# A change to a kernel

A Trainium2 kernel in raw Bass. Each change is traced through the code before it is run; then its result is given, and at the end why.

## The inputs

From the reference program:

~~~python
D_MODEL = 2048
BATCH = 1
SEQ = 256
DEPTH = 1
DEC_BATCH = 8
DEC_SEQ = 8
PAST_LEN = 2048
PAGE_SIZE = 128
NORM_EPS = 1e-6
RWKV_HEAD_DIM = 64
RWKV_WIDTH = D_MODEL // 2
RWKV_HEADS = RWKV_WIDTH // RWKV_HEAD_DIM
W_LORA = 96
A_LORA = 96
G_LORA = 256
RWKV_PROJ = 3 * RWKV_WIDTH + W_LORA + A_LORA + G_LORA
RWKV_GN_EPS = 64e-5
V_DIM = 128
MLA_WIDTH = D_MODEL - RWKV_WIDTH
MLA_HEADS = MLA_WIDTH // V_DIM
Q_LORA = 512
KV_LORA = 256
NOPE_DIM = 128
ROPE_DIM = 64
ROPE_THETA = 10000.0
MLA_SCALE = (NOPE_DIM + ROPE_DIM) ** -0.5
Q_BLOCK = 128
IN_PROJ = RWKV_PROJ + Q_LORA + KV_LORA + ROPE_DIM
MIX_WIDTH = RWKV_WIDTH + MLA_WIDTH
MEM_TOKENS = 256
MEM_HEADS = 4
MEM_HEAD_DIM = 128
MEM_WIDTH = MEM_HEADS * MEM_HEAD_DIM
MEM_SCALE = MEM_HEAD_DIM ** -0.5
N_GROUPS = 4
EXPERTS_PER_GROUP = 8
N_EXPERTS = N_GROUPS * EXPERTS_PER_GROUP
TOP_K = 2
EXPERT_FF = 512
MOE_BLOCK = 128
kernel_name = "hymba_rwkv7_mla_hmoe_step"
F32 = jnp.float32
~~~

The reference program's inputs, by name, type and shape:

~~~text
x_prompt: float32 [1, 256, 2048]
x_sample: float32 [8, 8, 2048]
mem_prompt: float32 [1, 256, 2048]
cache_kv_latent: float32 [1, 160, 128, 256]
cache_k_rope: float32 [1, 160, 128, 64]
cache_mem_k: float32 [1, 8, 256, 4, 128]
cache_mem_v: float32 [1, 8, 256, 4, 128]
state_rwkv: float32 [1, 8, 16, 64, 64]
state_rwkv_shift: float32 [1, 8, 3520]
page_table: int32 [8, 16]
ln_mix_g: float32 [1, 2048]
w_in: float32 [1, 2048, 4352]
rwkv_mu: float32 [1, 3520]
rwkv_w0: float32 [1, 1024]
rwkv_w_w2: float32 [1, 96, 1024]
rwkv_a0: float32 [1, 1024]
rwkv_w_a2: float32 [1, 96, 1024]
rwkv_w_g2: float32 [1, 256, 1024]
rwkv_k_k: float32 [1, 1024]
rwkv_k_a: float32 [1, 1024]
rwkv_r_k: float32 [1, 16, 64]
rwkv_gn_g: float32 [1, 1024]
rwkv_gn_b: float32 [1, 1024]
mla_q_norm_g: float32 [1, 512]
mla_w_qb: float32 [1, 512, 1536]
mla_kv_norm_g: float32 [1, 256]
mla_w_kvb: float32 [1, 256, 2048]
w_out: float32 [1, 2048, 2048]
ln_mem_g: float32 [1, 2048]
mem_norm_g: float32 [1, 2048]
w_mq: float32 [1, 2048, 512]
w_mk: float32 [1, 2048, 512]
w_mv: float32 [1, 2048, 512]
w_mo: float32 [1, 512, 2048]
ln_moe_g: float32 [1, 2048]
w_router_c: float32 [1, 2048, 4]
b_router_c: float32 [1, 4]
w_router_f: float32 [1, 2048, 32]
b_router_f: float32 [1, 32]
w_gate: float32 [1, 32, 2048, 512]
w_up: float32 [1, 32, 2048, 512]
w_down: float32 [1, 32, 512, 2048]
final_norm_g: float32 [2048]
~~~

## The kernel

This version passes the check below. Parts that the changes do not touch are left out, as marked.

~~~python
import math
from contextlib import ExitStack
import concourse.bass as bass
import numpy as np
from concourse import mybir
F32 = mybir.dt.float32
I32 = mybir.dt.int32
ALU = mybir.AluOpType
ACT = mybir.ActivationFunctionType
AX = mybir.AxisListType
D = 2048
DT = D // 128
SEQ, NB, ND = 256, 8, 8
TILE = (128, 128, NB * ND)
T = sum(TILE)
# ... lines 16 to 27 left out
NE = NG * EG
FF = 512
SL = 64
# ... lines 31 to 56 left out
        at, n = TABLE_AT[name]
# ... lines 58 to 75 left out
    same = p % 32 // ND == q // ND
# ... lines 77 to 94 left out
class Shared:
    def __init__(self):
        self.finished = []
    def semaphore(self, nc, name):
        self.finished.append(nc.alloc_semaphore(name))
        return self.finished[-1]
# ... lines 101 to 108 left out
        at, n = VECTOR_AT[name]
        return self.vectors[:, at:at + n]
    def table(self, name):
        at, n = TABLE_AT[name]
# ... lines 113 to 122 left out
def front_and_project(nc, d, S, outs):
    total = len(IN_TILES)
    MIXED = [s for s, (t, _, _) in enumerate(IN_TILES) if t < 28]
    with ExitStack() as ctx:
        sem = lambda n: S.semaphore(nc, "in_" + n)
        sb = lambda n, s, t=F32: ctx.enter_context(nc.sbuf_tensor(n, s, t))
        ps = lambda n: ctx.enter_context(nc.psum_tensor(n, [128, 512], F32))
        wh0 = sb("w_in_high0", [128, DT, 128], FR); x_ss = sb("x_ss", [128, 3]); x_root = sb("x_root", [128, 3]); x_inv = sb("x_inv", [128, 3])
        one_mu = sb("one_mu", [128, 28]); ends = sb("mix_ends", [128, 2, 9, 14]); one_ka = sb("one_ka", [128, HP]); neg_kk = sb("neg_kk", [128, HP])
        with nc.sbuf_tensor("x_tokens", [128, 3, D], F32) as x, nc.sbuf_tensor("vector_rows", [128, 2, 128], F32) as rows, nc.sbuf_tensor("prev_rows", [8, RPROJ], F32) as prev_rows:
# ... lines 133 to 137 left out
        last = S.st_out[0:126, 0:256]
# ... lines 139 to 144 left out
        sq, nrm, root = part(0, T), part(1, T), part(2, T)
# ... lines 146 to 160 left out
        squares = [S.xh[:, :, :].rearrange("p t n -> p (t n)")[:, D * e:D * e + D] for e in (0, 1, 0)]
# ... lines 162 to 526 left out
CHAIN = [(1, 0), (2, 3), (4, 5), (6, 7)] + [(0, 0)] * 5
# ... lines 528 to 532 left out
    both = lambda m, q, e: [((m, q, h), e) for h in range(2)]
# ... lines 534 to 544 left out
        first, second = CHAIN[c]
# ... lines 546 to 569 left out
def rwkv_heads(nc, d, S, outs, sb):
    with ExitStack() as ctx:
        sem = lambda n: S.semaphore(nc, n)
        ident = S.ident
        X_W, SOLVE_W, TMP_W = 5120, HP * 576, 3840
        names = [("cum", FULL), ("epos", HP * 336), ("bb", FULL), ("tmp", TMP_W), ("einv", FULL), ("X", X_W), ("solve", SOLVE_W), ("st_in", 2048), ("extra", 512)]
        at = {n: sum(w for _, w in names[:i]) for i, (n, _) in enumerate(names)}
        S.arena = sb("rw_arena", [128, sum(w for _, w in names)])
        S.at_X, S.at_solve = at["X"], at["solve"]
# ... lines 579 to 595 left out
        rows = {n: x[:, 0:2048].rearrange("p (m n) -> p m n", n=128) for n, x in tok.items()}
# ... lines 597 to 605 left out
        S.nn = flat("X", 0, 4096).rearrange("p (c j n) -> p c j n", c=NCH, j=HP)
        assert at["epos"] == at["cum"] + FULL and HP * 336 >= 2560 and at["tmp"] == at["bb"] + FULL and FULL + 1536 == 4096
        S.y = y = S.al
# ... lines 609 to 614 left out
        bank = [ctx.enter_context(nc.psum_tensor(f"hb{i}", [128, 512], F32)) for i in range(8)]
# ... lines 616 to 618 left out
        B = lambda n: bank[AT[n] % 8]
# ... lines 620 to 641 left out
        with nc.Block() as block:
# ... lines 643 to 708 left out
            def _(pe):
# ... lines 710 to 953 left out
                for c in range(HP + 1):
                    first, second = CHAIN[c]
# ... lines 956 to 982 left out
            def _(act):
# ... lines 984 to 1048 left out
                def squares(p):
# ... lines 1050 to 1079 left out
            def _(dve):
# ... lines 1081 to 1093 left out
                def evict(n):
# ... lines 1095 to 1100 left out
                    src, halves = B(n)[:, :], lambda x: S.table(x).rearrange("p (z t) -> p z t", z=2).unsqueeze(1).to_broadcast([128, 8, 2, CH])
# ... lines 1102 to 1188 left out
                def invert(p):
                    empty_of(dve, "A", ("gs", p))
                    dve.reciprocal(inv_g[p], inv_g[p]).then_inc(g_inverted, 1)
# ... lines 1192 to 1207 left out
                for c in range(HP + 1):
                    first, second = CHAIN[c]
# ... lines 1210 to 1232 left out
def mla_project(nc, d, S, outs):
    with ExitStack() as ctx:
        sb = lambda n, s, t=F32: ctx.enter_context(nc.sbuf_tensor(n, s, t))
        ps = lambda n, s=(128, 512): ctx.enter_context(nc.psum_tensor(n, list(s), F32))
        sem = lambda n: S.semaphore(nc, n)
# ... lines 1238 to 1242 left out
        squares = S.q_lat[:, 0, 0:6, :]
        bank = [ps(f"p_proj{i}") for i in range(4)]; p_rot = [ps("p_rot0"), ps("p_rot1")]; p_tok = [ps("p_tok0"), ps("p_tok1")]
        qb_in = [sem("qb_in_first"), sem("qb_in_rest")]; kvb_in = sem("kvb_in")
        produced = sem("q_produced"); copied = [sem("q_copied_v"), sem("q_copied_a")]; gained = sem("q_gained"); squared = sem("feature_squared"); sums_made = sem("feature_sums_made"); summed = sem("feature_summed"); rooted = sem("feature_rooted")
        inverted = sem("feature_inverted"); turned_by = sem("rope_scaled"); key_steps = sem("key_steps"); latents = sem("latents_made")
# ... lines 1248 to 1258 left out
        at = {output: k for k, output in enumerate(outputs)}
# ... lines 1260 to 1441 left out
def mla_prompt(nc, d, S):
    with ExitStack() as ctx:
        sb = lambda n, s, t=F32: ctx.enter_context(nc.sbuf_tensor(n, s, t))
        ps = lambda n, s=(128, 1024): ctx.enter_context(nc.psum_tensor(n, list(s), F32))
        sem = lambda n: S.semaphore(nc, n)
# ... lines 1447 to 1453 left out
        with nc.Block() as block:
            @block.sync
            def _(sp):
                sp.wait_ge(q_apart, 2)
                for a in range(4):
                    rows = slice(32 * a, 32 * a + 32)
# ... lines 1460 to 1462 left out
                for a in range(4):
                    rows = slice(32 * a, 32 * a + 32)
# ... lines 1465 to 1468 left out
            def _(pool):
# ... lines 1470 to 1472 left out
                last_row = pool.to_reg(NPHYS * 8 - 1)
# ... lines 1474 to 1554 left out
            def _(act):
                def exponentials(g):
# ... lines 1557 to 1560 left out
                    for x in range(4):
                        act.activation(prob[:, g % 2, x, 0:w], score[:, g % 2, x, 0:w], ACT.Exp, bias=stat[:, 1, g, x:x + 1], scale=MLA_SCALE,
                                       accum_out=stat[:, 2, g, x:x + 1]).then_inc(exped, 1)
# ... lines 1564 to 1572 left out
NBUF = 3
NCB = (KVL + ROPE) // 32
def page_buffers(nc, S, sb):
    S.lat = [sb(f"lat{i}", [128, NPG, KVL]) for i in range(NBUF)]; S.rope = [sb(f"rope{i}", [128, NPG, ROPE]) for i in range(NBUF)]
    S.key_turned = S.semaphore(nc, "k_turned")
    S.lat_in = [S.semaphore(nc, f"lat_in{i}") for i in range(NBUF)]; S.rope_in = [S.semaphore(nc, f"rope_in{i}") for i in range(NBUF)]
def first_keys(S, c):
    home, at = (S.lat[NBUF - 1], 512 * c) if c < 8 else (S.rope[NBUF - 1], 512 * (c - 8))
# ... lines 1581 to 1584 left out
def gather_pages(pool, d, S, b, last_row):
    for cache, dst, signal in ((d['cache_kv_latent'][0], S.lat, S.lat_in), (d['cache_k_rope'][0], S.rope, S.rope_in)):
        pool.indirect_dma_start(out=dst[b % NBUF][:, :, :].rearrange("p k n -> p (k n)"), out_offset=None, in_=cache.rearrange("i (r k) n -> (i r) (k n)", r=8),
                                in_offset=bass.IndirectOffsetOnAxis(ap=S.page_rows[:, b:b + 1], axis=0), bounds_check=last_row, oob_is_err=False).then_inc(signal[b % NBUF], 16)
def mla_sample(nc, d, S):
    with ExitStack() as ctx:
        sb = lambda n, s, t=F32: ctx.enter_context(nc.sbuf_tensor(n, s, t))
        ps = lambda n, s=(128, 512): ctx.enter_context(nc.psum_tensor(n, list(s), F32))
        sem = lambda n: S.semaphore(nc, n)
# ... lines 1594 to 1603 left out
        with nc.Block() as block:
# ... lines 1605 to 1609 left out
            def _(pool):
                last_row = pool.to_reg(NPHYS * 8 - 1)
# ... lines 1612 to 1766 left out
def heads_out(nc, d, S):
    w = d['w_out'][0].rearrange("(t p) n -> p t n", p=128)
    with ExitStack() as ctx:
        sem = lambda n: S.semaphore(nc, "ho_" + n)
        sb = lambda n, s, t=F32: ctx.enter_context(nc.sbuf_tensor("ho_" + n, s, t))
        ps = lambda n: ctx.enter_context(nc.psum_tensor("ho_" + n, [128, 512], F32))
# ... lines 1773 to 1856 left out
def memory_in(nc, d, S, outs):
# ... lines 1858 to 1860 left out
    with ExitStack() as ctx:
        sb = lambda n, s, t=F32: ctx.enter_context(nc.sbuf_tensor(n, s, t))
        sem = lambda n: S.semaphore(nc, "mi_" + n)
# ... lines 1864 to 1868 left out
        squares = spare[:, D:D + 4 * T]; total, part = squares[:, 0:2 * T], squares[:, 2 * T:4 * T]
        mem_k = spare[:, D + 4 * T:D + 4 * T + 1024].rearrange("p (i n) -> p i n", i=2); x_root, x_inv = (spare[:, D + 4 * T + 1024 + T * i:D + 4 * T + 1024 + T * i + T] for i in range(2))
        mem_ss = sb("mem_ss", [128, 2, 2]); mem_sum = sb("mem_sum", [128, 2]); mem_root = sb("mem_root", [128, 2]); mem_inv = sb("mem_inv", [128, 2])
        bank = [ctx.enter_context(nc.psum_tensor(f"mi_bank{i}", [128, 512], F32)) for i in range(8)]
# ... lines 1873 to 2069 left out
def memory_attend(nc, d, S):
    with ExitStack() as ctx:
        sb = lambda n, s, t=F32: ctx.enter_context(nc.sbuf_tensor(n, s, t))
        ps = lambda n, s=(128, 1024): ctx.enter_context(nc.psum_tensor(n, list(s), F32))
        sem = lambda n: S.semaphore(nc, n)
# ... lines 2075 to 2081 left out
        S.wmo_in = [sem(f"wmo_in{i}") for i in range(4)]
# ... lines 2083 to 2235 left out
STILLS = (10, 21)
RING = NE - len(STILLS)
HALF = NE // 2
def load_still(sp, d, S, g, k):
    before = sum(n for _, _, n in S.still_parts[g][:k])
    at, first, n = S.still_parts[g][k]
    sp.dma_start(at[:, FF * first:FF * first + FF * n], w_granule(d, 4 + g % 2, STILLS[g // 2])[:, FF * before:FF * before + FF * n]).then_inc(S.still_in[g], 16)
def still_tile(S, g, t):
    for at, first, n in S.still_parts[g]:
# ... lines 2245 to 2247 left out
def memory_out_and_route(nc, d, S):
    T = S.T
    with ExitStack() as ctx:
        sb = lambda n, s, t=F32: ctx.enter_context(nc.sbuf_tensor(n, s, t))
        ps = lambda n, s=(128, 512): ctx.enter_context(nc.psum_tensor(n, list(s), F32))
        sem = lambda n: S.semaphore(nc, n)
        w_out = [out_weights(S), sb("w_mo", [128, MEMH, D // 2])]
        w_router, bias, xT, ident = S.w_router, S.router_bias, S.xT, S.ident
        x2 = [S.w[4][:, 0:D], S.w[4][:, D:2 * D], S.w[5][:, 0:D]]; gains = S.w[5][:, D:2 * D]
        w_gained = sb("w_router_gained", [128, DT, NG + NE]); logitsT = sb("logits_T", [NG + NE, T])
        squares = S.tables_sb[:, TABLE_AT["centre"][0] + MEMH * T:TABLE_AT["centre"][0] + MEMH * T + 3 * 512].rearrange("p (i n) -> p i n", i=3); ss = sb("x2_ss", [128, 3, 4]); ssum = sb("x2_ssum", [128, 3]); root = sb("x2_root", [128, 3]); inv = sb("x2_inv", [128, 3]); early_root = sb("early_root", [128, 1])
# ... lines 2259 to 2267 left out
        sel = sb("sel", [128, 3, NE])
        valid = sb("valid", [128, 3])
        before = S.tables_sb[:, TABLE_W - 128:TABLE_W]
# ... lines 2271 to 2286 left out
        with nc.Block() as block:
# ... lines 2288 to 2314 left out
            def _(pool):
# ... lines 2316 to 2349 left out
                for i in range(3):
                    pool.tensor_scalar(S.row_of[:, i, :, 0], sel[:, i, :], 0.0, token[:, i:i + 1], ALU.mult, ALU.add).then_inc(rows_made, 1)
            @block.tensor
            def _(pe):
# ... lines 2354 to 2389 left out
                for i, n in enumerate(TILE):
                    for ii in range(i):
                        pe.matmul(p_pos[:, 32 * i:32 * i + 32], ones, sel[:, ii, :], start=(ii == 0), stop=False)
                    mm = pe.matmul(p_pos[:, 32 * i:32 * i + 32], before[:, :], sel[:, i, :], start=(i == 0), stop=True)
                mm.then_inc(positions, 1)
                for i in range(3):
                    mm = pe.matmul(p_count[:, 0:NE], ones, sel[:, i, :], start=(i == 0), stop=(i == 2))
                mm.then_inc(counted, 1)
                unread(p_turn[4], 1)
            @block.scalar
            def _(act):
# ... lines 2401 to 2407 left out
                def square_rows(use):
# ... lines 2409 to 2413 left out
                    act.activation(squares[0:n, i, :], p_turn[use % 5][0:n, :], ACT.Square, accum_out=ss[0:n, i, q:q + 1]).then_inc(turn_squared, 1)
# ... lines 2415 to 2422 left out
                act.activation(root[:, :], ssum[:, :], ACT.Sqrt, bias=S.eps[:, :], scale=1.0 / D).then_inc(rooted, 1)
# ... lines 2424 to 2426 left out
                act.wait_ge(inverted, 1)
                for i, n in enumerate(TILE):
# ... lines 2429 to 2432 left out
                    act.activation(S.h3[0:n, i, :, :], S.h3[0:n, i, :, :], ACT.Copy, scale=inv[0:n, i:i + 1]).then_inc(h3_scaled, 1)
            @block.vector
            def _(dve):
# ... lines 2436 to 2443 left out
                dve.tensor_tensor(w_gained[:, :, :], w_router[:, :, :], S.vec("ln_moe").unsqueeze(2).to_broadcast([128, DT, NG + NE]), ALU.mult).then_inc(gained, 1)
# ... lines 2445 to 2457 left out
                dve.tensor_reduce(ssum[:, :], ss[:, :, :], AX.X, ALU.add).then_inc(summed, 1)
                dve.wait_ge(rooted, 1)
                dve.reciprocal(inv[:, :], root[:, :]).then_inc(inverted, 1)
                dve.wait_ge(inverted, 1)
# ... lines 2462 to 2488 left out
                dve.tensor_tensor(sel[:, :, :].rearrange("p a (g e) -> p a g e", g=NG), hot4, spread(hot), ALU.mult).then_inc(sel_ready, 1)
# ... lines 2490 to 2505 left out
                step(dve.scalar_tensor_tensor(S.pos_of[:, :, 0:NE], p_pos[:, 0:96].rearrange("p (a e) -> p a e", a=3), 1.0, sel[:, :, :], ALU.add, ALU.mult))
# ... lines 2507 to 2509 left out
def experts(nc, d, S, outs, ident):
    with ExitStack() as ctx:
        sb = lambda n, s, t=F32: ctx.enter_context(nc.sbuf_tensor(n, s, t))
        ps = lambda n, s=(128, 512): ctx.enter_context(nc.psum_tensor(n, list(s), F32))
        sem = lambda n: S.semaphore(nc, n)
        sel = sb("slot_sel", [128, 3, 2 * SL]); rowf = sb("rowf", [128, 1]); weight = sb("slot_weight", [128, 1]); row = sb("row", [128, 1], I32)
        xg = sb("xg", [128, 8, 128])
        xgT = sb("xgT", [128, 8, 2, SL])
        act_g = sb("act_g", [128, FF // 2]); hid = sb("hid", [128, FF // 2])
        hidT = sb("hidT", [128, 2, 2, SL])
        y = sb("y_slots", [128, D // 2])
        w_still = sb("w_still", [128, 5 * FF])
        p_xg = ps("p_xg", (128, 1024)); p_xgT = ps("p_xgT", (128, 1024)); p_g = ps("p_g"); p_u = ps("p_u"); p_y = ps("p_y", (128, 1024))
        w = S.w
        w_free = [sem(f"w_free{g}") for g in range(6)]
        w_in = S.w_in
        sel_made = sem("sel_made"); gathered = [sem("gathered_first"), sem("gathered_last")]; rows_found = sem("rows_found")
        xg_v = sem("xg_v"); xg_a = sem("xg_a"); xgT_done = sem("xgT_done"); xgT_v = sem("xgT_v"); xgT_a = sem("xgT_a")
# ... lines 2528 to 2538 stand in the diff
            with eng.If(most < SL + 1):
                end(0)
            with eng.Else():
                with eng.Fori(1, SLOTS_MAX // SL) as r:
                    body(r)
                end(SLOTS_MAX // SL - 1)
            eng.nop()
        with nc.Block() as block:
            @block.sync
            def _(sp):
                def load(g, e, r, unused=0):
                    sp.wait_ge(w_free[g], NE * r + e - unused)
                    sp.dma_start(w[g][:, :], w_granule(d, g, e)).then_inc(w_in[g], 16)
                def body(r):
                    if not isinstance(r, int):
                        for g in range(6):
                            load(g, 0, r)
                    first = 1
                    for still in STILLS:
                        with sp.Fori(first, still) as e:
# ... lines 2559 to 2563 left out
                            load(g, still + 1, r, 1)
                        for g in range(4):
                            load(g, still + 1, r)
                        if isinstance(r, int) and first == 1:
                            most = largest(sp)
                        first = still + 2
# ... lines 2570 to 2577 stand in the diff
                S.still_parts[3].append((w_still, 0, 5))
                load_still(sp, d, S, 2, 2)
                load_still(sp, d, S, 3, 0)
                load_still(sp, d, S, 3, 1)
                def end(last):
# ... lines 2583 to 2600 stand in the diff
                def gather(b):
                    for i in range(3):
                        for h in range(2):
                            mm = pe.matmul(p_xg[SL * h:SL * h + SL, 512 * b:512 * b + 512], sel[:, i, SL * h:SL * h + SL],
                                           S.h3[:, i, 8 * h + 4 * b:8 * h + 4 * b + 4, :].rearrange("k t p -> k (t p)"),
                                           start=(i == 0), stop=(i == 2))
                    mm.then_inc(gathered[b], 1)
                def find_rows(k):
                    for i in range(3):
                        mm = pe.matmul(p_g[:, 256:260], sel[:, i, :], S.row_of[:, i, bass.ds(k, 1), :].rearrange("k e c -> k (e c)"),
                                       start=(i == 0), stop=(i == 2))
                    mm.then_inc(rows_found, 1)
                def turn_tokens(n):
                    pe.wait_ge(xg_v, n)
                    pe.wait_ge(xg_a, n)
                    for t in range(8):
                        mm = pe.transpose(p_xgT[:, 128 * t:128 * t + 128], xg[:, t, :], ident[:, :])
                    mm.then_inc(xgT_done, 1)
                def turn_hidden(n):
                    pe.wait_ge(hid_done, n)
# ... lines 2621 to 2630 stand in the diff
                            for h in range(2):
                                mm = pe.matmul(acc[SL * h:SL * h + SL, 0:FF // 2], xgT[:, t, g // 2, :], w[g][:, FF * t + FF // 2 * h:FF * t + FF // 2 * h + FF // 2],
                                               start=(g < 2 and t == 0), stop=(g >= 2 and t == 7))
                        mm.then_inc(w_free[g], 1)
                def down(g, r, e, skipped):
                    still = isinstance(e, int) and e in STILLS
                    kept = 2 * STILLS.index(e) + g if still else 0
# ... lines 2638 to 2641 left out
                    for j in range(2):
                        for b in range(2):
                            for h in range(2):
                                t = 4 * j + 2 * h + b
                                tile = still_tile(S, kept, t) if still else w[4 + g][:, 512 * t:512 * t + 512]
                                mm = pe.matmul(p_y[SL * h:SL * h + SL, 512 * b:512 * b + 512], hidT[:, j, g, :], tile,
                                               start=(g == 0 and j == 0), stop=(g == 1 and j == 1))
                    mm.then_inc(w_free[4 + g], 1)
                def body(r):
                    if isinstance(r, int):
                        pe.wait_ge(w_in[0], 16)
                        pe.matmul(p_y[:, 0:512], ident[:, :], w[0][:, 0:512], start=True, stop=True)
# ... lines 2654 to 2658 left out
                    def expert(e, skipped=0):
                        n = NE * r + e + 1
                        up(n)
# ... lines 2662 to 2671 left out
                    first = 0
                    for skipped, still in enumerate(STILLS):
                        with pe.Fori(first, still) as e:
                            expert(e, skipped)
                        expert(still)
                        if isinstance(r, int) and first == 0:
                            most = largest(pe)
                        first = still + 1
# ... lines 2680 to 2715 stand in the diff
                slot_shift = S.shift[:, 0:1]
                def select(k):
                    slots = S.slot_of[:, :].rearrange("p (q s) -> p q s", s=2)[:, bass.ds(k, SL), :].rearrange("p q s -> p (q s)")
                    for i in range(3):
                        ins = dve.tensor_scalar(sel[:, i, :], slots, slot_shift, S.pos_of[:, i, bass.ds(k, 1)], ALU.add, ALU.is_equal)
                    ins.then_inc(sel_made, 1)
                def copy_xg(n):
                    dve.wait_ge(gathered[0], n)
                    dve.tensor_copy(xg[:, 0:4, :].rearrange("p t q -> p (t q)"), p_xg[:, 0:512]).then_inc(xg_v, 1)
                def copy_rows(n):
                    dve.wait_ge(rows_found, n)
                    dve.tensor_scalar(rowf[:, :], p_g[:, 257:258], S.no_row[:, :], None, ALU.mult).then_inc(row_sum, 1)
                    dve.wait_ge(row_sum, 3 * n - 2)
                    dve.scalar_tensor_tensor(rowf[:, :], p_g[:, 256:257], S.row_base[:, :], rowf[:, :], ALU.add, ALU.subtract).then_inc(row_sum, 1)
                    dve.tensor_copy(weight[:, :], p_g[:, 258:259]).then_inc(row_sum, 1)
                def copy_xgT(n):
                    dve.wait_ge(xgT_done, n)
                    dve.tensor_copy(xgT[:, 0:4, :, :].rearrange("p t h s -> p (t h s)"), p_xgT[:, 0:512]).then_inc(xgT_v, 1)
                def hidden(n):
                    dve.wait_ge(y_free, n)
                    dve.wait_ge(row_sum, 3 * n)
                    dve.tensor_copy(row[:, :], rowf[:, :]).then_inc(row_made, 1)
                    dve.wait_ge(silu_done, n)
                    dve.scalar_tensor_tensor(hid[:, :].rearrange("s (k p) -> s p k", k=2), p_u[:, 0:FF // 2].rearrange("s (p k) -> s p k", k=2), weight[:, :],
                                             act_g[:, :].rearrange("s (p k) -> s p k", k=2), ALU.mult, ALU.mult).then_inc(hid_done, 1)
                def copy_hidT(n):
                    dve.wait_ge(hid_turned, n)
                    dve.tensor_copy(hidT[:, :, :, :].rearrange("p j h s -> p (j h s)"), p_xgT[:, 0:256]).then_inc(hidT_done, 1)
                def copy_y(n):
                    dve.wait_ge(w_free[5], n)
                    dve.tensor_copy(y[:, 0:512], p_y[:, 0:512]).then_inc(y_v, 1)
                def body(r):
                    if isinstance(r, int):
# ... lines 2749 to 2754 stand in the diff
                    copy_xg(NE * r + 1)
                    copy_rows(NE * r + 1)
                    copy_xgT(NE * r + 1)
                    def expert(e):
                        n = NE * r + e + 1
# ... lines 2760 to 2764 left out
                        copy_xgT(n + 1)
                        copy_y(n)
                    with dve.Fori(0, HALF) as e:
                        expert(e)
                    most = largest(dve) if isinstance(r, int) else None
# ... lines 2770 to 2807 stand in the diff
                def copy_xg(n):
                    act.wait_ge(gathered[1], n)
                    act.copy(xg[:, 4:8, :].rearrange("p t q -> p (t q)"), p_xg[:, 512:1024]).then_inc(xg_a, 1)
                def copy_xgT(n):
                    act.wait_ge(xgT_done, n)
                    act.copy(xgT[:, 4:8, :, :].rearrange("p t h s -> p (t h s)"), p_xgT[:, 512:1024]).then_inc(xgT_a, 1)
                def silu(n):
                    act.activation(act_g[:, :], p_g[:, 0:FF // 2], ACT.Silu).then_inc(silu_done, 1)
                def copy_y(n):
# ... lines 2817 to 2822 stand in the diff
                        silu(n)
                        copy_xg(n + 1)
                        copy_xgT(n + 1)
                        copy_y(n)
                    with act.Fori(0, HALF) as e:
                        act.wait_ge(w_free[3], NE * r + e + 1)
                        rest(NE * r + e + 1)
                    most = largest(act) if isinstance(r, int) else None
                    with act.Fori(HALF, NE - 1) as e:
# ... lines 2832 to 2855 stand in the diff
                last_row = pool.to_reg(2 * T - 1)
                pool.nop().then_inc(y_free, 1)
                def scatter(n):
                    pool.wait_ge(row_made, n)
                    pool.wait_ge(y_v, n)
                    pool.wait_ge(y_a, n)
                    pool.nop(nofuse=True)
                    pool.indirect_dma_start(out=halves, out_offset=bass.IndirectOffsetOnAxis(ap=row[:, 0:1], axis=0),
                                            in_=y[:, :], in_offset=None, bounds_check=last_row, oob_is_err=False, compute_op=ALU.add).then_inc(y_out, 16)
                    pool.wait_ge(y_out, 16 * n)
                    pool.nop().then_inc(y_free, 1)
                def body(r):
                    if not isinstance(r, int):
                        scatter(NE * r)
                    with pool.Fori(0, HALF) as e:
                        scatter(NE * r + e + 1)
                    most = largest(pool) if isinstance(r, int) else None
                    with pool.Fori(HALF, NE - 1) as e:
                        scatter(NE * r + e + 1)
# ... lines 2875 to 2880 stand in the diff
        sb = lambda n, s, t=F32: ctx.enter_context(nc.sbuf_tensor(n, s, t))
        sem = lambda n: ctx.enter_context(nc.semaphore(n))
        S = Shared()
        S.T = T
        S.x2_dram = nc.dram_tensor("x2_dram", [T, D], F32).ap()
        S.last_dram = nc.dram_tensor("last_dram", [126, 256], F32).ap()
        S.xT_dram = nc.dram_tensor("xT_dram", [128, DT * T], F32).ap()
        S.tables_sb = sb("tables_sb", [128, TABLE_W]); S.vectors = sb("vectors", [128, 256]); S.eps = sb("eps", [128, 1])
        S.ident = S.table("ident")
        S.slot_of = sb("slot_of", [128, 3 * SL]); S.no_row = sb("no_row", [128, 1]); S.row_base = sb("row_base", [128, 1]); S.row_of = sb("row_of", [128, 3, NE, 4])
        S.pos_of = sb("pos_of", [128, 3, NE + 1]); S.most = sb("most", [128, 1], I32); S.shift = sb("shift", [128, 1])
        S.shifted = sem("shifted"); S.w_in = [sem(f"w_in_e{g}") for g in range(6)]
        low = sb("low", [128, 3 * D]); S.low_row = low
        at = [0]
        def part(n, *shape):
            size = math.prod(shape)
            out = low[0:n, at[0]:at[0] + size]
            at[0] += size
            assert at[0] <= 3 * D
            return out.rearrange("p (a b) -> p a b", a=shape[0]) if len(shape) == 2 else out
        S.qa, S.kv, S.kr, S.k, S.sg, S.st_out = part(128, 4, T), part(128, 2, T), part(64, T), part(128, 8, T), part(128, 2, T), part(128, 512)
        at[0] = 0
        S.mem_kT, S.mem_v, S.mem_q = part(128, MEMH, MEM), part(128, 2, 512), part(128, MEMH, T)
        S.mem_o = S.tables_sb[:, TABLE_AT["centre"][0]:TABLE_AT["centre"][0] + MEMH * T].rearrange("p (h n) -> p h n", h=MEMH)
        S.o_lat = low[:, 0:2 * MH * T].rearrange("p (c h n) -> p c h n", c=2, h=MH)
        S.probT_s = low[:, 2 * MH * T:2 * MH * T + 1024].rearrange("p (j n) -> p j n", j=8)
        S.h3 = low[:, :].rearrange("p (i t q) -> p i t q", i=3, t=DT)
        with ExitStack() as c1:
# ... lines 2909 to 2911 left out
            with ExitStack() as c2:
# ... lines 2913 to 2915 left out
                with ExitStack() as c3:
                    sb3 = lambda n, s, t=F32: c3.enter_context(nc.sbuf_tensor(n, s, t))
                    S.xh, S.xl = sb3("x_high", [128, DT, T], FR), sb3("x_low", [128, DT, T], FR); S.raw = [sb3(f"w_in_raw{i}", [128, DT, 128]) for i in range(RAWS)]
                    S.prev = sb3("mix_prev", [128, 28, NB]); S.raw_in = [S.semaphore(nc, f"raw_in{i}") for i in range(RAWS)]
# ... lines 2920 to 2929 left out
            S.q_lat = cq.enter_context(nc.sbuf_tensor("q_lat", [128, 2, MH, T], F32))
            with ExitStack() as c2:
# ... lines 2932 to 2935 left out
                with ExitStack() as c3:
                    S.qn = c3.enter_context(nc.sbuf_tensor("qn", [128, 4, T], F32)); S.w_qb = c3.enter_context(nc.sbuf_tensor("w_qb", [128, 4, MH * (NOPE + ROPE)], F32))
                    mla_project(nc, d, S, outs)
                at = TABLE_AT["centre"][0]
                assert at + D <= TABLE_AT["cos"][0] and at + 3 * NB * 64 <= TABLE_AT["after64"][0]
                late_table = S.tables_sb[:, at:at + D]
# ... lines 2942 to 2955 left out
            memory_in(nc, d, S, outs)
            with ExitStack() as c2:
                S.mem_k_s = c2.enter_context(nc.sbuf_tensor("mem_k_s", [128, NB, 2, 512], F32))
                memory_attend(nc, d, S)
            S.w = [sb1(f"w_expert{g}", [128, 4096]) for g in range(6)]
            mix_row, x_row = S.mix[:, :, :].rearrange("p t n -> p (t n)"), S.xT[:, :, :].rearrange("p t n -> p (t n)")
            table_row = S.tables_sb[:, TABLE_AT["headsum"][0]:TABLE_W]
            S.still_parts = [[(mix_row, 0, 8)], [(x_row, 0, 5), (x_row, 5, 2), (x_row, 7, 1)], [(mix_row, 8, 2), (x_row, 8, 2), (table_row, 0, 4)], [(table_row, 4, 3)]]
# ... lines 2964 to 2971 stand in the diff
def kernel(**inputs):
    import concourse.bacc as _bacc
    from concourse.bass_utils import run_bass_kernel_spmd as _run
    nc = _bacc.Bacc("TRN2", target_bir_lowering=False, num_devices=1)
    arrays, d = {}, {}
    for name, value in list(inputs.items()) + [("tables", tables())]:
        a = np.ascontiguousarray(value)
        arrays[f"in_{name}_dram"] = a
        d[name] = nc.dram_tensor(f"in_{name}_dram", a.shape, mybir.dt.from_np(a.dtype), kind="ExternalInput").ap()
    outs = [nc.dram_tensor(f"out_{i}_dram", shape, F32, kind="ExternalOutput").ap() for i, shape in enumerate(OUTPUTS)]
    build(nc, d, outs)
    results = _run(nc, [arrays], core_ids=[0]).results[0]
    return tuple(results[f"out_{i}_dram"] for i in range(len(OUTPUTS)))
~~~

## The check

Each version is built for the chip and then run in the instruction-level simulator with its race detector on. The run must end, and the outputs must be finite and agree with the reference within bounds. A version can fail by a data race, a semaphore race, a deadlock, NaN or inf, wrong values, a read of memory that it has not written, or a refusal by the build. The simulator fills memory that was never written with NaN and refuses most reads of bytes that still belong to an earlier tile. The race detector takes semaphore waits and drains, with what follows from them, as order. Queue order serves between TensorE's matmuls and transposes, except in the row-tile case below; on another engine it does not order a compute instruction's write after an earlier compute instruction's read, whatever the distance. It also counts as data races, when nothing orders them, two engines on one PSUM bank and 32-partition quadrant, reads included; two matmuls from different row tiles of one tiling mode into one bank and quadrant; and two Pool instructions in which different Q7 cores both read or both write the same 16 partitions, the cores being counted from each operand's start partition. A wait on an engine's compute instruction covers its earlier compute instructions. Most reads of SBUF or PSUM bytes last written under another tensor's name are refused, padding included.

## Change 1, to the kernel above

~~~diff
--- before.py
+++ after.py
@@ -2528,11 +2528,14 @@
         gate_up = sem("gate_up"); silu_done = sem("silu_done"); hid_done = sem("hid_done"); hid_turned = sem("hid_turned")
         hidT_done = sem("hidT_done"); y_done = sem("y_done"); y_v = sem("y_v"); y_a = sem("y_a"); y_out = sem("y_out"); y_free = sem("y_free")
         halves = S.x2_dram.rearrange("t (h n) -> (t h) n", h=2)
-        row_sum = sem("row_sum"); row_made = sem("row_made"); sel_turned = sem("sel_turned"); scattered = sem("scattered"); last_added = sem("last_added"); y_kept = sem("y_kept")
-        selT = xg[:, 0:3, :]; into = [(p_xgT[:, 0:512], p_xgT[:, 512:1024], p_xg[:, 0:512], p_xg[:, 512:1024]), (p_g, p_u, p_y[:, 0:512], p_y[:, 512:1024])]
-        into.append((p_xgT[:, 0:512], p_xgT[:, 512:1024])); pair_sum = p_xg[:, 0:1]; pairs_summed = sem("final_pairs_summed")
-        ss = sb("final_ss", [128, 3, 4]); x = S.final_x; squares = S.w[1][:, 0:D]; out = [S.w[3][:, 0:D], S.w[4][:, 0:D], S.w[5][:, 0:D // 2]]
-        squared = sem("final_squared"); root = sem("final_root"); inverted = sem("final_inverted"); ready = sem("out_ready"); stored = sem("stored")
+        row_sum = sem("row_sum"); row_made = sem("row_made"); y_kept = sem("y_kept")
+        g_rows = xg[:, :, :].rearrange("p t q -> p (t q)"); g_in = sem("final_g_in"); ones_set = sem("final_ones"); g_spread = sem("final_g_spread"); g_kept = sem("final_g_kept"); g_folded = sem("final_g_folded"); g_times = sem("final_g_times")
+        g_parts = {1: [(64, 512, 256, p_u[:, 256:512])], 3: [(0, 0, 512, p_xg[:, 0:512]), (0, 512, 512, p_xg[:, 512:1024]), (64, 0, 512, p_xgT[:, 512:1024]), (64, 768, 256, p_g[:, 256:512])]}
+        ss = sb("final_ss", [128, 4, 4]); x = S.final_x; g_full, g_fold, slot_x = S.final_g; xs_in = sem("final_slots_in"); slot_added = sem("final_slot_added"); index = sb("final_index", [128, 1], I32); indexed = sem("final_indexed")
+        squares = [S.w[1][:, 0:D], S.w[1][:, 0:D], S.w[1][:, 0:D // 2], S.w[1][:, D:D + D // 2]]; out = [S.w[3][:, 0:D], S.w[0][:, 0:D], S.w[2][:, 0:D // 2], S.w[2][:, D // 2:D]]
+        pair_sum = [None, None, p_u[:, 0:1], p_u[:, 1:2]]; pairs_summed = sem("final_pairs_summed")
+        squared = sem("final_squared"); root = sem("final_root"); inverted = sem("final_inverted"); ready = sem("out_ready"); second_ready = sem("out_second_ready")
+        stored = [sem("prompt_stored"), sem("samples_stored")]; slots_stored = sem("slots_stored")
         largest = lambda eng: eng.value_load(S.most[0:1, 0:1], min_val=1, max_val=SLOTS_MAX)
         def rounds(eng, body, end):
             most = body(0)
@@ -2570,8 +2573,6 @@
                     with sp.Fori(first, NE) as e:
                         for g in range(6):
                             load(g, e, r)
-                    for g in range(4):
-                        sp.wait_ge(w_free[g], NE * r + NE)
                     sp.nop(nofuse=True)
                     if isinstance(r, int):
                         return most
@@ -2583,18 +2584,19 @@
                     sp.wait_ge(w_free[5], NE * last + STILLS[-1] + 1)
                     sp.wait_ge(y_kept, 1)
                     for i in range(2):
-                        sp.dma_start(S.final_x[i], S.x2_dram[128 * i:128 * i + 128, :]).then_inc(S.final_in[i], 16)
+                        sp.dma_start(x[i], S.x2_dram[128 * i:128 * i + 128, :]).then_inc(S.final_in[i], 16)
                     for h in range(2):
-                        sp.dma_start(S.final_x[2][64 * h:64 * h + 64, :], S.x2_dram[SEQ:T, D // 2 * h:D // 2 * h + D // 2]).then_inc(S.final_in[2], 16)
-                    sp.dma_start(S.final_g, d['final_norm_g'].unsqueeze(0).to_broadcast([128, D])).then_inc(S.final_g_in, 16)
+                        sp.dma_start(x[2][64 * h:64 * h + 64, :], S.x2_dram[SEQ:T, D // 2 * h:D // 2 * h + D // 2]).then_inc(S.final_in[2], 16)
+                    sp.wait_ge(ready, 1)
+                    sp.dma_start(outs[0][0, 0:128, :], out[0]).then_inc(stored[0], 16)
+                    sp.wait_ge(ready, 2)
                     for h in range(2):
-                        sp.dma_start(S.final_g_halves[64 * h:64 * h + 64, :], d['final_norm_g'][D // 2 * h:D // 2 * h + D // 2].unsqueeze(0).to_broadcast([64, D // 2])).then_inc(S.final_g_in, 16)
-                    for i in range(2):
-                        sp.wait_ge(ready, i + 1)
-                        sp.dma_start(outs[0][0, 128 * i:128 * i + 128, :], out[i]).then_inc(stored, 16)
-                    sp.wait_ge(ready, 3)
-                    sp.dma_start(outs[1].rearrange("b t n -> (b t) n")[:, 0:D // 2], out[2][0:64, :]).then_inc(stored, 16)
-                    sp.wait_ge(stored, 64)
+                        sp.dma_start(outs[1].rearrange("b t n -> (b t) n")[:, D // 2 * h:D // 2 * h + D // 2], out[2][64 * h:64 * h + 64, :]).then_inc(stored[1], 16)
+                    sp.wait_ge(second_ready, 1)
+                    sp.dma_start(outs[0][0, 128:256, :], out[1]).then_inc(stored[0], 16)
+                    for kind in range(2):
+                        sp.wait_ge(stored[kind], 32)
+                    sp.wait_ge(slots_stored, 32)
                 rounds(sp, body, end)
             @block.tensor
             def _(pe):
@@ -2621,10 +2623,18 @@
                     for j in range(2):
                         mm = pe.transpose(p_xgT[:, 128 * j:128 * j + 128], hid[:, 128 * j:128 * j + 128], ident[:, :])
                     mm.then_inc(hid_turned, 1)
-                def up(n):
+                def spread_gain(n, g):
+                    pe.wait_ge(g_in, 32 * n)
+                    pe.wait_ge(ones_set, n)
+                    for at, first, width, bank in g_parts[g]:
+                        mm = pe.matmul(bank, sel[at:at + 1, 0, :], g_rows[at:at + 1, first:first + width], start=True, stop=True)
+                    mm.then_inc(g_spread, 1)
+                def up(n, last=None):
                     pe.wait_ge(xgT_v, n)
                     pe.wait_ge(xgT_a, n)
                     for g in range(4):
+                        if last is not None and g in g_parts:
+                            spread_gain(last, g)
                         pe.wait_ge(w_in[g], 16 * n)
                         acc = (p_g, p_u)[g % 2]
                         for t in range(8):
@@ -2680,36 +2690,23 @@
                     with pe.Fori(first, NE - 1) as e:
                         expert(e, len(STILLS))
                     n = NE * r + NE
-                    for i in range(3):
-                        mm = pe.transpose(p_xg[:, 128 * i:128 * i + 128], sel[:, i, :], ident[:, :])
-                    mm.then_inc(sel_turned, 1)
-                    up(n)
+                    up(n, r + 1)
                     turn_hidden(n)
                     pe.wait_ge(hidT_done, n)
                     pe.wait_ge(y_free, n)
                     down(0, r, NE - 1, len(STILLS))
                     down(1, r, NE - 1, len(STILLS))
-                    pe.wait_ge(y_v, n)
-                    pe.wait_ge(y_a, n)
                     pe.nop(nofuse=True)
                     if isinstance(r, int):
                         return most
                 def end(last):
-                    for i in range(2):
-                        for b in range(2):
-                            for h in range(2):
-                                hh = slice(SL * h, SL * h + SL)
-                                pe.matmul(into[i][2 * b + h][:, :], selT[hh, i, :], y[hh, 512 * b:512 * b + 512], start=True, stop=True).then_inc(scattered, 1)
-                    for b in range(2):
-                        pe.wait_ge(last_added, 1 + b)
+                    pe.wait_ge(hid_done, NE * (last + 1))
+                    for i in (2, 3):
+                        pe.wait_ge(squared, i + 1)
                         for h in range(2):
-                            hh = slice(SL * h, SL * h + SL)
-                            pe.matmul(into[2][b][hh, :], selT[hh, 2, 0:64], y[hh, 512 * b:512 * b + 512], start=True, stop=True).then_inc(scattered, 1)
-                    pe.wait_ge(squared, 3)
-                    for h in range(2):
-                        for k in range(2):
-                            ins = pe.matmul(pair_sum[64 * h:64 * h + 64, :], ident[:, 64 * k:64 * k + 64], ss[:, 2, 0:1], start=(k == 0), stop=(k == 1))
-                    ins.then_inc(pairs_summed, 1)
+                            for k in range(2):
+                                ins = pe.matmul(pair_sum[i][64 * h:64 * h + 64, :], ident[:, 64 * k:64 * k + 64], ss[:, i, 0:1], start=(k == 0), stop=(k == 1))
+                        ins.then_inc(pairs_summed, 1)
                 rounds(pe, body, end)
             @block.vector
             def _(dve):
@@ -2749,6 +2746,7 @@
                         dve.memset(S.shift[:, :], 0.0).then_inc(S.shifted, 1)
                         dve.wait_ge(S.shifted, 1)
                     else:
+                        copy_y(NE * r)
                         dve.tensor_scalar(S.shift[:, :], S.shift[:, :], float(SL), None, ALU.add).then_inc(S.shifted, 1)
                         dve.wait_ge(S.shifted, r + 1)
                     select(0)
@@ -2770,38 +2768,46 @@
                     with dve.Fori(HALF, NE - 1) as e:
                         expert(e)
                     n = NE * r + NE
-                    dve.wait_ge(sel_turned, r + 1)
-                    dve.tensor_copy(selT.rearrange("p i q -> p (i q)"), p_xg[:, 0:384])
+                    dve.memset(sel[:, 0, :], 1.0).then_inc(ones_set, 1)
                     hidden(n)
                     copy_hidT(n)
-                    copy_y(n)
                     return most
-                def add_last(i):
-                    dve.wait_ge(S.final_in[i], 16)
+                def keep_gain(last):
+                    dve.wait_ge(w_free[5], NE * last + STILLS[-1] + 1)
+                    dve.wait_ge(g_spread, 2 * last + 2)
+                    dve.tensor_copy(g_full[:, 0:1024], p_xg[:, :]).then_inc(g_kept, 1)
+                def index_samples():
+                    dve.tensor_scalar(rowf[:, :], rowf[:, :], float(2 * SEQ), float(4 * T), ALU.is_lt, ALU.mult).then_inc(indexed, 1)
+                    dve.wait_ge(indexed, 1)
+                    dve.tensor_copy(index[:, :], rowf[:, :]).then_inc(indexed, 1)
+                    dve.wait_ge(indexed, 2)
+                    dve.tensor_tensor(index[:, :], index[:, :], row[:, :], ALU.add).then_inc(indexed, 1)
+                    dve.wait_ge(indexed, 3)
+                    dve.tensor_scalar(index[:, :], index[:, :], -2 * SEQ, None, ALU.add).then_inc(indexed, 1)
+                def add_slots(last):
+                    dve.wait_ge(xs_in, 16)
+                    dve.wait_ge(w_free[5], NE * (last + 1))
                     for b in range(2):
-                        for h in range(2):
-                            dve.wait_ge(scattered, 4 * i + 2 * b + h + 1)
-                            o = x[i][:, 1024 * h + 512 * b:1024 * h + 512 * b + 512]
-                            dve.tensor_tensor(o, o, into[i][2 * b + h][:, :], ALU.add).then_inc(last_added, 1)
-                def add_halves():
-                    dve.wait_ge(S.final_in[2], 32)
-                    for b in range(2):
-                        dve.wait_ge(scattered, 8 + 2 * b + 2)
-                        o = x[2][:, 512 * b:512 * b + 512]
-                        dve.tensor_tensor(o, o, into[2][b], ALU.add).then_inc(last_added, 1)
-                def scale(i):
+                        o = slot_x[:, 512 * b:512 * b + 512]
+                        dve.tensor_tensor(o, o, p_y[:, 512 * b:512 * b + 512], ALU.add).then_inc(slot_added, 1)
+                def invert(i):
                     dve.wait_ge(root, i + 1)
                     dve.reciprocal(ss[:, i, 2:3], ss[:, i, 1:2]).then_inc(inverted, 1)
+                def scale(i, rows, gain):
+                    invert(i)
                     dve.wait_ge(inverted, i + 1)
-                    dve.wait_ge(S.final_g_in, 48)
-                    dve.scalar_tensor_tensor(out[i], x[i], ss[:, i, 2:3], S.final_g if i < 2 else S.final_g_halves, ALU.mult, ALU.mult).then_inc(ready, 1)
+                    dve.scalar_tensor_tensor(out[i], rows, ss[:, i, 2:3], gain, ALU.mult, ALU.mult).then_inc(ready, 1)
                 def end(last):
-                    add_last(0)
-                    add_last(1)
-                    add_halves()
-                    scale(0)
-                    scale(1)
-                    scale(2)
+                    keep_gain(last)
+                    index_samples()
+                    dve.wait_ge(g_kept, 4)
+                    scale(0, x[0], g_full)
+                    add_slots(last)
+                    dve.wait_ge(g_folded, 2)
+                    invert(1)
+                    scale(2, x[2], g_fold)
+                    dve.wait_ge(slot_added, 2)
+                    scale(3, slot_x, g_fold)
                 rounds(dve, body, end)
             @block.scalar
             def _(act):
@@ -2817,6 +2823,8 @@
                     act.wait_ge(w_free[5], n)
                     act.copy(y[:, 512:1024], p_y[:, 512:1024]).then_inc(y_a, 1)
                 def body(r):
+                    if not isinstance(r, int):
+                        copy_y(NE * r)
                     copy_xg(NE * r + 1)
                     copy_xgT(NE * r + 1)
                     def rest(n):
@@ -2832,24 +2840,40 @@
                         act.wait_ge(w_free[3], NE * r + e + 1)
                         rest(NE * r + e + 1)
                     n = NE * r + NE
+                    act.wait_ge(xgT_done, n)
+                    for h in range(2):
+                        act.dma_start(g_rows[64 * h:64 * h + 1, :], d['final_norm_g'].unsqueeze(0)[:, D // 2 * h:D // 2 * h + D // 2]).then_inc(g_in, 16)
                     act.wait_ge(w_free[3], n)
                     silu(n)
                     act.activation(ss[:, 0, 3:4], S.eps[:, :], ACT.Sqrt)
-                    copy_y(n)
                     return most
                 def end(last):
-                    for i in range(3):
-                        act.wait_ge(last_added, (4, 8, 10)[i])
-                        if i:
-                            act.wait_ge(squared, i)
-                        act.activation(squares[:, 0:x[i].shape[-1]], x[i], ACT.Square, accum_out=ss[:, i, 0:1]).then_inc(squared, 1)
+                    act.wait_ge(w_free[5], NE * last + STILLS[-1] + 1)
+                    act.wait_ge(g_spread, 2 * last + 2)
+                    act.copy(g_full[:, 1024:1536], p_xgT[:, 512:1024]).then_inc(g_kept, 1)
+                    act.copy(g_full[:, 1792:2048], p_g[:, 256:512]).then_inc(g_kept, 1)
+                    act.wait_ge(hid_done, NE * (last + 1))
+                    act.copy(g_full[:, 1536:1792], p_u[:, 256:512]).then_inc(g_kept, 1)
+                    def square_root(i, rows):
+                        act.activation(squares[i], rows, ACT.Square, accum_out=ss[:, i, 0:1]).then_inc(squared, 1)
                         if i < 2:
                             act.wait_ge(squared, i + 1)
                         else:
-                            act.wait_ge(pairs_summed, 1)
-                        act.activation(ss[:, i, 1:2], ss[:, i, 0:1] if i < 2 else pair_sum, ACT.Sqrt, bias=S.eps[:, :], scale=1.0 / D).then_inc(root, 1)
-                    act.wait_ge(ready, 3)
-                    act.dma_start(outs[1].rearrange("b t n -> (b t) n")[:, D // 2:D], out[2][64:128, :]).then_inc(stored, 16)
+                            act.wait_ge(pairs_summed, i - 1)
+                        act.activation(ss[:, i, 1:2], ss[:, i, 0:1] if i < 2 else pair_sum[i], ACT.Sqrt, bias=S.eps[:, :], scale=1.0 / D).then_inc(root, 1)
+                    act.wait_ge(S.final_in[0], 16)
+                    square_root(0, x[0])
+                    act.wait_ge(S.final_in[1], 16)
+                    act.wait_ge(squared, 1)
+                    square_root(1, x[1])
+                    act.wait_ge(S.final_in[2], 32)
+                    act.wait_ge(squared, 2)
+                    square_root(2, x[2])
+                    act.wait_ge(g_times, 1)
+                    act.wait_ge(inverted, 2)
+                    act.activation(out[1], out[1], ACT.Copy, scale=ss[:, 1, 2:3]).then_inc(second_ready, 1)
+                    act.wait_ge(slot_added, 2)
+                    square_root(3, slot_x)
                 rounds(act, body, end)
             @block.gpsimd
             def _(pool):
@@ -2875,6 +2899,27 @@
                     return most
                 def end(last):
                     pool.nop().then_inc(y_kept, 1)
+                    pool.wait_ge(w_free[5], NE * last + STILLS[-1] + 1)
+                    pool.wait_ge(row_made, NE * (last + 1))
+                    pool.indirect_dma_start(out=slot_x, out_offset=None, in_=halves, in_offset=bass.IndirectOffsetOnAxis(ap=row[:, 0:1], axis=0),
+                                            bounds_check=last_row, oob_is_err=False).then_inc(xs_in, 16)
+                    pool.wait_ge(g_kept, 4)
+                    for h in range(2):
+                        pool.tensor_copy(g_fold[64 * h:64 * h + 64, :], g_full[64 * h:64 * h + 64, D // 2 * h:D // 2 * h + D // 2]).then_inc(g_folded, 1)
+                    pool.wait_ge(g_folded, 2)
+                    pool.wait_ge(w_free[3], NE * (last + 1))
+                    pool.wait_ge(S.final_in[1], 16)
+                    pool.tensor_tensor(out[1], x[1], g_full, ALU.mult).then_inc(g_times, 1)
+                    last_prompt, last_sample = pool.to_reg(2 * SEQ - 1), pool.to_reg(2 * NB * ND - 1)
+                    pool.wait_ge(g_times, 1)
+                    pool.wait_ge(ready, 3)
+                    pool.wait_ge(indexed, 4)
+                    pool.wait_ge(stored[1], 32)
+                    pool.indirect_dma_start(out=outs[1].rearrange("b t (h n) -> (b t h) n", h=2), out_offset=bass.IndirectOffsetOnAxis(ap=index[:, 0:1], axis=0),
+                                            in_=out[3], in_offset=None, bounds_check=last_sample, oob_is_err=False).then_inc(slots_stored, 16)
+                    pool.wait_ge(stored[0], 32)
+                    pool.indirect_dma_start(out=outs[0].rearrange("o s (h n) -> (o s h) n", h=2), out_offset=bass.IndirectOffsetOnAxis(ap=row[:, 0:1], axis=0),
+                                            in_=out[3], in_offset=None, bounds_check=last_prompt, oob_is_err=False).then_inc(slots_stored, 16)
                 rounds(pool, body, end)
 def build(nc, d, outs):
     with ExitStack() as ctx:
@@ -2964,8 +3009,8 @@
             S.still_in = [sem(f"w_still_in{g}") for g in range(4)]
             memory_out_and_route(nc, d, S)
             S.final_x = [mix_row[:, 0:D], mix_row[:, D:2 * D], mix_row[:, 2 * D:2 * D + D // 2]]
-            S.final_g = x_row[:, 0:D]; S.final_g_halves = x_row[:, D:D + D // 2]
-            S.final_g_in = S.semaphore(nc, "final_g_in"); S.final_in = [S.semaphore(nc, f"final_in{i}") for i in range(3)]
+            S.final_g = [x_row[:, 0:D], x_row[:, D:D + D // 2], x_row[:, D + D // 2:2 * D]]
+            S.final_in = [S.semaphore(nc, f"final_in{i}") for i in range(3)]
             experts(nc, d, S, outs, S.ident)
 OUTPUTS = [(1, SEQ, D), (NB, ND, D), (1, 1, SEQ, KVL), (1, 1, SEQ, ROPE), (1, 1, MEM, MEMH, 128), (1, 1, MEM, MEMH, 128), (1, 1, 2 * HP, HD, HD),
            (1, 1, RPROJ), (1, NB, ND, KVL), (1, NB, ND, ROPE), (1, NB, 2 * HP, HD, HD), (1, NB, RPROJ)]
~~~

### Trace

1. The diff, in order.
- Declarations: `sel_turned`, `scattered`, `last_added` and `selT` go. `g_rows` (a view of `xg`), `g_parts`, a four-row `ss`, `index`, four `squares` and `out` views of `w`, `pair_sum` in `p_u`, and about thirteen semaphores arrive.
- SP: the trailing `w_free[0..3]` waits and gain loads go. Stores now use `stored[0]`, `stored[1]` and `second_ready`.
- PE: `spread_gain` runs inside the last `up`. The selection transposes and scatter matmuls go, and the pair sums move to `p_u`.
- DVE: `copy_y(NE*r)` moves to the next round, `sel[:, 0, :]` is set to 1, and `keep_gain`, `index_samples`, `add_slots` and new scales appear.
- ACT: `copy_y` moves, two gain-row DMAs go into `xg`, three gain copies are added, and it scales `out[1]`.
- Pool: `slot_x` gather, `g_fold` copies, `x[1]*g_full`, two indirect stores.
- Build: `final_g` becomes three pieces of `x_row`.

2. Does the gain DMA overwrite `xg` while it is read? ACT waits `xgT_done >= n` first, with n = 32 in round 0. That completion covers the token transposes of expert 31, the last readers, and they waited for both `xg_v` and `xg_a`. Two DMAs add 32 per round, and PE waits `g_in >= 32*(r+1)`, the full count: 32, 64, and so on. Next round's `copy_xg` waits `gathered`, later in PE order than the spread. Closed.

3. Is `sel[:, 0, :]` still needed when DVE sets it? Before the memset DVE has finished `copy_xgT(32)`, hence `xgT_done >= 32`, and `copy_rows(32)`, hence `rows_found >= 32`. Both gather and row matmuls are complete. PE reads the ones after `ones_set >= r+1`. Next round's `select(0)` follows `hidden(n)`, whose `silu_done` wait rests on `w_free[3] >= n`, after every spread. Closed.

4. Spread matmuls: lhsT is `[1,128]` and rhs `[1,width]`, both starting at partition 0 or both at 64. Outputs are at most 512 fp32 columns. Columns assembled: 0:1024 from `p_xg`, 1024:1536 from `p_xgT`, 1536:1792 from `p_u`, 1792:2048 from `p_g`. The row-64 offsets 0, 512 and 768 match.
Does `start=True` break an open group? The `p_u` spread precedes g=1, which itself starts `p_u`. The `p_g` spread precedes g=3, after g=2 stopped `p_g`. The later `p_u` start clears bits in columns 256:512 but leaves their data, as the Trainium skill's PSUM page states. Nothing accumulates there again.

5. Row tiles: row 0 goes only to the two `p_xg` banks, row 64 to `p_u`, `p_xgT` upper and `p_g`. No bank receives two different row tiles of that mode. Neighbouring `up` matmuls are K=128, so the same-mode collision named by the check does not arise.

6. Readers of those banks before the spread: `copy_rows` and DVE's `copy_xg` precede `ones_set`. ACT's `copy_xgT(32)` precedes `xgT_a >= 32`. `hidden(31)` precedes `hid_done` in `turn_hidden(31)`.
Afterwards `turn_hidden(32)` uses `p_xgT[:, 0:256]`, while ACT reads the other bank. ACT's `p_u` copy waits `hid_done >= NE*(last+1)`, so it does not meet DVE's `hidden`. DVE alone reads `p_xg`. Closed.

7. Moved `copy_y`: take r=1. DVE and ACT wait `w_free[5] >= 32` and write `y`. Pool's `scatter(32)` at the start of its body waits `y_v >= 32` and `y_a >= 32`, now met by these moved copies. Was `y` free? `down(32)` waited `y_free >= 32`, meaning scatter 31 completed. The next `down(33)` writes `p_y` after `y_free >= 33`, which needs scatter 32 and so both copies. In the last round `y_v` stops one short, and PE's removed waits were the remaining consumers there. No missing increment results.

8. `x_row` and `mix_row`: still weights occupy them until expert 21. `w_free[5] >= 32*last+22` precedes each writer: SP's `x` loads, DVE's and ACT's `g_full` copies, and Pool's gather. Pool's `g_fold` follows `g_kept >= 4`. The pieces are 0:2048, 2048:3072 and 3072:4096, disjoint.
Could skipped out-of-bounds slots leave `slot_x` unwritten? Columns 3072:4096 hold tiles from `(x_row, 5, 2)` and `(x_row, 7, 1)`, written through the same tensor. They are finite. Those rows compute harmless numbers and their store is skipped too.

9. `w` reuse: `out[0]` in `w[3]`, `out[1]` in `w[0]`, `out[2]`/`out[3]` in `w[2]`, squares in `w[1]`. DVE arrives through `silu_done` of expert 32, ACT through `w_free[3]`, Pool by an explicit wait. All PE reads of `w[0..3]` are complete. SP's deleted waits guarded nothing SP writes now. Squares 0, 1 and 2 overlap, but `squared >= 1` and `squared >= 2` separate them, and square 3 uses other columns.

10. `row`, `rowf` and `index`: DVE passed `hid_turned`, which follows PE's wait on `hid_done`, so the writes of `row` and the reads of `rowf` are complete. Each of the four index steps waits `indexed`. A prompt row r<512 becomes r+768, at least 768. A sample row 512..639 becomes 0..127. An unused row of 640 or more becomes at least 128. The bound 127 selects only samples. The unused row value comes from tables left out; the existing scatter relies on it lying outside 0..639. Values are far below 2^24, exact on DVE.

11. Values: prompts and samples in `x` lack expert 31's last-round addition. `slot_x` gathers `x2_dram` after `scatter(31)` completed through `y_out`, then adds `p_y` after `w_free[5] >= NE*(last+1)`. The partition pair s and s+64 holds the token's halves, so the pair sum over 64 gives the full norm and `g_fold` the right gain. The `Sqrt` uses scale 1/D. Corrected rows replace plain rows: Pool waits `stored[1] >= 32` before `outs[1]` and `stored[0] >= 32` before `outs[0]`.

12. Pair sums in `p_u`: the first wait, `squared >= 3`, covers ACT's earlier `p_u` copy. ACT reads column 0 after `pairs_summed >= 1`. PE writes column 1 only at `squared >= 4`, issued after ACT's column-0 read, and a wait covers earlier instructions. No bank conflict.

13. Can the tail cycle? ACT copies; with DVE's copy `g_kept` reaches 4. Pool folds. ACT makes roots 1, 2, 3, with PE meeting squared 3. DVE gives inverted 1, ready 1, slot additions, inverted 2 and 3, ready 2. ACT then scales `out[1]` (`g_times >= 1`, `inverted >= 2`) and does `square_root(3)` after `slot_added >= 2`. PE sums, root 4, then `ready` reaches 3. SP needs only ready 1, ready 2 and `second_ready`. Pool needs ready 3 and the stores. SP finally sees `slots_stored >= 32`. No cycle.

14. Pool compute: the folds touch partitions 0-63 and 64-127, which are disjoint. The 128-partition multiply, whose cores map differently from the second fold, follows `g_folded >= 2`. Pool has no PSUM operand. DVE's `scale(2)` waits for both folds. Closed.

15. New SBUF is `index` and a few `ss` columns, tiny. Semaphores grow by about eight net. The total is not printed, so it stays a small risk.

16. No fault is found. The riskiest access is the gain spread into live PSUM banks and into `xg`/`sel`, closed by `pe.wait_ge(ones_set, n)` together with `act.wait_ge(xgT_done, n)`. What remains is the unprinted unused-row value and semaphore total. The forecast is a pass.

Verdict before the run: it passes the check (chance of passing: 82 in 100).

### Result

The version failed with a data race.

~~~text
RaceCondition: Serialization hazard (Pool instruction with Q7 core 4 reading SBUF partitions 64-79 then Pool instruction with Q7 core 0 reading SBUF partitions 64-79): the earlier instruction completes at semaphore $240 >= 16 and engine Pool has only waited for $240 >= 0 when the current instruction issues; two Q7 cores both reading, or both writing, the same 16 SBUF partitions at the same time can corrupt data and hang the Pool engine (seen on trn2 hardware). Make the Pool engine wait for the earlier instruction's completion before it issues the current one.
Earlier instruction:
I-13644 :  PL DMACopy wait:S[row_made]>=32 out=[dt.float32@xT_again_set+3072:[[5120, 128], [1, 1024]]] in=[dt.float32@x2_dram_set:[[1024, 640], [1, 1024]], dt.int32@row_set:[[1, 128], [1, 1]], R[Pool_val_639_13591]] queue=qPoolDynamic mode=Copy oob_is_err=False cce_op=AluOpType.bypass single_packet=False ant_dge_precooked=False  update:S[final_slots_in]+=16
Current instruction:
I-13647 :  PL TensorCopy out=[dt.float32@xT_again_set+329728:[[5120, 64], [1, 1024]]] in=[dt.float32@xT_again_set+328704:[[5120, 64], [1, 1024]]]  update:S[final_g_folded]++1
~~~

## Trying a fix

The earlier instruction, I-13644, is the gather of `slot_x`, raising `xs_in` by 16: its Q7 core 4 reads partitions 64-79. The current one, I-13647, is the fold with `h` = 1: its input offset 328704 is 64 * 5120 + 1024, so it starts at partition 64, where core 0 reads 64-79. Between them stand only `pool.wait_ge(g_kept, 4)` and the first fold; $240, the gather's signal, is never awaited on Pool. Only DVE waits `xs_in`, in `add_slots`. The change added both instructions; step 14 compared the folds with each other and the multiply, not with the gather. A repair must make Pool wait `xs_in >= 16` before the fold. The wait beside `g_kept` covers both folds. The multiply already waits `g_folded`, and the later scatters start at partition 0 after `g_times`.

~~~diff
--- before.py
+++ after.py
@@ -2905,4 +2905,5 @@
                                             bounds_check=last_row, oob_is_err=False).then_inc(xs_in, 16)
                     pool.wait_ge(g_kept, 4)
+                    pool.wait_ge(xs_in, 16)
                     for h in range(2):
                         pool.tensor_copy(g_fold[64 * h:64 * h + 64, :], g_full[64 * h:64 * h + 64, D // 2 * h:D // 2 * h + D // 2]).then_inc(g_folded, 1)
~~~

The gather is complete at `xs_in >= 16` before either fold issues, so core 4 and core 0 no longer meet on partitions 64-79. The gather needs only `w_free[5]`, `row_made` and Pool's finished scatters, none of which wait for the folds, so no cycle arises. `end` runs once, so 16 is the full count. No space or semaphore is added. A fault hidden behind the first one, likely in left-out lines, is the remaining risk. Chance of passing: 86 in 100.

The patched version passed the check.

The run bears out the missing Pool wait on `xs_in`: with it alone added, the check passes in the simulator. The patch cures the fault and keeps the change. It gives up the overlap of the gather with both folds, though only the `h = 1` fold needs the order. Waiting just before that fold, or gathering after `pool.wait_ge(g_folded, 2)`, would also serve. So the sentence that a repair must make Pool wait `xs_in >= 16` before the fold is too strong: a gather issued after the folds are complete needs no such wait.

## Why change 1 failed

The rule comes from the check: two Pool instructions in which different Q7 cores, counted from each operand's start partition, both read or both write the same 16 partitions must be ordered, here by a semaphore wait. Before the change Pool's `end` held only a `nop`, and each `scatter` ran `pool.wait_ge(y_out, 16 * n)` right after its indirect DMA, so no indirect DMA stayed open.

A chip would be exposed too: this hazard is real on trn2. No chip run is shown.

The trace in hindsight. Step 14 went wrong: it noticed that cores "map differently" for the multiply, but applied that to the multiply alone. The `pool.indirect_dma_start` into `slot_x`, added just above the folds in the same hunk, with `ap=row[:, 0:1]` over 128 partitions, was never on its list.

Step 16 repeated the error by finding no fault and naming the gain spread as the riskiest access. The recounts hold: r + 768 for prompt rows, net growth of eight semaphores, and the `x_row` pieces in step 8. Step 10 overcounts when it says that each of the four index steps waits `indexed`: the first has no such wait and needs none, and three waits stand between the four. Step 13's freedom from a cycle is borne out: the patched version, with one more Pool wait in that tail, ran to its end.

To carry over. Check a Pool compute instruction against every earlier Pool instruction not yet waited for, indirect DMAs with their offset operand included, wherever an operand of either starts at a partition other than 0. Count cores from each operand's start, and ask whether different cores both read or both write the same 16 partitions. If so, look for a Pool wait on the earlier instruction's own semaphore, or on work that itself waited for it, or for an explicit plain drain of Pool between the two; where the earlier one is a compute instruction, a wait on a later Pool compute instruction serves too; a wait on unrelated work of other engines, such as `g_kept` here, does not cover it.
